# A change to a kernel

A Trainium2 kernel in Tile. Each change is traced through the code before it is run; then its result is given, and at the end why.

## The inputs

From the reference program:

~~~python
D_MODEL = 2048
BATCH = 1
SEQ = 256
DEPTH = 1
DEC_BATCH = 8
DEC_SEQ = 1
PAST_LEN = 256
PAGE_SIZE = 128
N_HEADS = 8
HEAD_DIM = 128
KV_HEADS = 2
HPG = N_HEADS // KV_HEADS
ATTN_DIM = N_HEADS * HEAD_DIM
KV_DIM = KV_HEADS * HEAD_DIM
POOL_DIM = D_MODEL - ATTN_DIM
POOL_WINDOWS = (2, 4, 8, 16)
POOL_GROUPS = len(POOL_WINDOWS)
POOL_GW = POOL_DIM // POOL_GROUPS
POOL_BUF = max(POOL_WINDOWS) - 1
N_BRANCH = 3
PROJ_DIM = ATTN_DIM + 2 * N_BRANCH * KV_DIM + N_BRANCH * N_HEADS + POOL_DIM
ROT_DIM = HEAD_DIM // 4
ROPE_THETA = 500000.0
CMP_LEN = 32
CMP_STRIDE = 16
CMP_HID = HEAD_DIM
SEL_BLOCK = 64
SEL_TOPK = 16
WINDOW = 512
WIN_QBLK = 128
SEL_QBLK = 64
D_FF = 4 * D_MODEL
EPS = 1e-6
SCALE = HEAD_DIM ** -0.5
FORCE_SCORE = 1e4
NEG_INF = -1e30
kernel_name = 'nsa_pool_hybrid_step'
_drawn_inputs = setup_inputs
def setup_inputs(seed: int = 0) -> dict:
    key = jax.random.key(seed)
    ks = jax.random.split(key, 24)
    f32 = jnp.float32
    nrm = lambda k, shape, scale: jax.random.normal(k, shape, f32) * scale
    gain = lambda k: 1.0 + 0.05 * jax.random.normal(k, (DEPTH, D_MODEL), f32)
    n_pages = PAST_LEN // PAGE_SIZE
    n_used = DEC_BATCH * n_pages
    n_phys = n_used + max(1, n_used // 4)
    wb = min(WINDOW, PAST_LEN)
    page_table = jax.random.permutation(ks[5], n_phys)[:n_used].reshape(DEC_BATCH, n_pages).astype(jnp.int32)
    return {
        'x_prompt': nrm(ks[0], (BATCH, SEQ, D_MODEL), 1.0),
        'x_sample': nrm(ks[1], (DEC_BATCH, DEC_SEQ, D_MODEL), 1.0),
        'cache_kv': nrm(ks[2], (DEPTH, n_phys, PAGE_SIZE, 4, KV_HEADS, HEAD_DIM), 1.0),
        'state_win_kv': nrm(ks[3], (DEPTH, DEC_BATCH, wb, 2, KV_HEADS, HEAD_DIM), 1.0),
        'state_pool': nrm(ks[4], (DEPTH, DEC_BATCH, POOL_BUF, POOL_DIM), 1.0),
        'page_table': page_table,
        'norm_mix_pre': gain(ks[6]),
        'w_in': nrm(ks[7], (DEPTH, D_MODEL, PROJ_DIM), D_MODEL ** -0.5),
        'cmp_pos_k': nrm(ks[8], (DEPTH, CMP_LEN, HEAD_DIM), 0.1),
        'cmp_w1_k': nrm(ks[9], (DEPTH, CMP_LEN * HEAD_DIM, CMP_HID), (CMP_LEN * HEAD_DIM) ** -0.5),
        'cmp_w2_k': nrm(ks[10], (DEPTH, CMP_HID, HEAD_DIM), CMP_HID ** -0.5),
        'cmp_pos_v': nrm(ks[11], (DEPTH, CMP_LEN, HEAD_DIM), 0.1),
        'cmp_w1_v': nrm(ks[12], (DEPTH, CMP_LEN * HEAD_DIM, CMP_HID), (CMP_LEN * HEAD_DIM) ** -0.5),
        'cmp_w2_v': nrm(ks[13], (DEPTH, CMP_HID, HEAD_DIM), CMP_HID ** -0.5),
        'pool_w': nrm(ks[14], (DEPTH, POOL_GROUPS, POOL_GW, POOL_GW), POOL_GW ** -0.5),
        'pool_scale': 0.5 + 0.1 * jax.random.normal(ks[15], (DEPTH, POOL_DIM), f32),
        'w_o': nrm(ks[16], (DEPTH, D_MODEL, D_MODEL), D_MODEL ** -0.5),
        'norm_mix_post': gain(ks[17]),
        'norm_mlp_pre': gain(ks[18]),
        'w_up': nrm(ks[19], (DEPTH, D_MODEL, D_FF), D_MODEL ** -0.5),
        'w_down': nrm(ks[20], (DEPTH, D_FF, D_MODEL), D_FF ** -0.5),
        'norm_mlp_post': gain(ks[21]),
    }
def setup_inputs(seed=0):
    import zlib
    import numpy as np
    out = dict(_drawn_inputs(seed))
    spreads = {}
    factors = {'cmp_pos_k': 8.0}
    for name, (base, spread) in spreads.items():
        noise = np.random.default_rng([zlib.crc32(name.encode()), seed]).standard_normal(out[name].shape)
        drawn = base * np.exp(spread * noise) if base else spread * noise
        out[name] = __import__('jax').numpy.asarray(drawn.astype(out[name].dtype))
    for name, factor in factors.items():
        out[name] = (out[name] * factor).astype(out[name].dtype)
    return out
~~~

## The kernel

This version passes the check below. Parts that the changes do not touch are left out, as marked.

~~~python
from contextlib import ExitStack
import numpy as np
import concourse.bass as bass
import concourse.tile as tile
from concourse import mybir
from concourse._compat import with_exitstack
F32 = mybir.dt.float32
F32R = mybir.dt.float32r
I32 = mybir.dt.int32
AF = mybir.ActivationFunctionType
ALU = mybir.AluOpType
AX = mybir.AxisListType
# ... lines 13 to 18 left out
KT = D // 128
# ... lines 20 to 91 left out
def nsa_pool_step(ctx: ExitStack, tc: tile.TileContext, ins, outs):
    nc = tc.nc
    (x_p, x_s, cache, st_win, st_pool, ptab, g_mix_pre, w_in, pos_k, w1_k, w2_k, pos_v, w1_v, w2_v,
# ... lines 95 to 97 left out
    def pool(stack, name, bufs, side="left", **kw):
        return stack.enter_context(tc.tile_pool(name=name, bufs=bufs, side=side, reuse_waits="tile", **kw))
    PS = bass.MemoryType.PSUM
    const = pool(ctx, "const", 1)
    big = pool(ctx, "big", 1)
    wp = pool(ctx, "wp", 3)
    ps_main = pool(ctx, "ps_main", 4, space=PS)
# ... lines 105 to 107 left out
        return ps_main.tile([128, 512], F32, name="pm", tag="pm")
# ... lines 109 to 113 left out
    def C(name, rows=128):
        o, w = _OFF[name]
        return cs[:rows, o:o + w]
    ident = C("ident")
    zst, tst, hst, ast, mst = ExitStack(), ExitStack(), ExitStack(), ExitStack(), ExitStack()
    zp = pool(zst, "zp", 1, side="right")
    tp = pool(tst, "tp", 2, side="right")
    hp = pool(hst, "hp", 1, side="right")
    h_hi = hp.tile([128, KT, T], F32R, name="h_hi")
    h_lo = hp.tile([128, KT, T], F32R, name="h_lo")
    xT = big.tile([128, KT, T], F32, name="xT", tag="X")
    allk = list(range(KT))
    plan, raws, halves = [], {}, {}
    done = {"dma": 0, "conv": 0}
    more = {"from": 0, "to": 0}
    def chunk(src, a, b):
        plan.append((src, a, b))
        return len(plan) - 1
    def dma_to(n):
        while done["dma"] < min(n, len(plan)):
            i = done["dma"]
            src, a, b = plan[i]
            raw = wp.tile([128, 2048], F32, name="raw", tag="raw")
            dst = raw[:, :a * b].rearrange("p (a b) -> p a b", a=a)
            if i == 0:
                for h in range(2):
                    s_ = slice(h * (a // 2), (h + 1) * (a // 2))
                    nc.sync.dma_start(dst[:, s_], src[:, s_])
            else:
                nc.sync.dma_start(dst, src)
            raws[i] = raw
            done["dma"] += 1
    def conv_to(h):
        while done["conv"] <= min(h, 2 * len(plan) - 1):
            i, j = divmod(done["conv"], 2)
            dma_to(i + 1)
            _, a, b = plan[i]
            hw = a * b // 2
# ... lines 152 to 159 stand in the diff
            nc.scalar.activation(wh, r, AF.Copy)
            nc.vector.tensor_tensor(wl, r, wh.bitcast(F32), op=ALU.subtract)
            halves[done["conv"]] = (wh.rearrange("p (a b) -> p a b", b=b), wl.rearrange("p (a b) -> p a b", b=b))
            done["conv"] += 1
            if j == 1:
                dma_to(i + 4)
    def mm3(out, wh, wl, xh, xl, first, last):
        nc.tensor.matmul(out, wh, xh, start=first, stop=False)
        nc.tensor.matmul(out, wh, xl, start=False, stop=False)
        nc.tensor.matmul(out, wl, xh, start=False, stop=last)
# ... lines 170 to 176 stand in the diff
            for h in range(2):
                if before:
                    before(2 * ci + h)
                hh = 2 * c + h
                conv_to(hh + 1)
                wh, wl = halves.pop(hh)
                for m in range(4):
                    s = slice(m * 128, (m + 1) * 128)
                    for k in range(2):
# ... lines 186 to 192 stand in the diff
                    yield
    clock = {"now": 0, "n": 0}
    waiting = []
    def later(d, fn):
        waiting.append((clock["now"] + d, clock["n"], fn))
        clock["n"] += 1
    def tick():
        clock["now"] += 1
        due = sorted(w for w in waiting if w[0] <= clock["now"])
        waiting[:] = [w for w in waiting if w[0] > clock["now"]]
        for _, _, fn in due:
            fn()
    def flush():
        while waiting:
            tick()
    def run(main, fill=None, ratio=1.0):
        acc_ = 0.0
        for _ in main:
            tick()
            acc_ += ratio
            while fill is not None and acc_ >= 1.0:
                acc_ -= 1.0
                if next(fill, "end") == "end":
                    fill = None
    def idle(n):
        for _ in range(n):
            yield
    def chain(*gens):
        for g_ in gens:
            yield from g_
# ... lines 223 to 227 left out
        live = {"a": a, "b": b}
# ... lines 229 to 241 left out
    z_kvw = lin_plan(w_in, 0, 2048, allk)
    z_u0 = lin_plan(w_in, 0, 2584, allk)
    cv = [chunk(w1_v[0, c * 2048:(c + 1) * 2048, :].rearrange("(k p) f -> p k f", p=128), 16, 128) for c in range(2)]
    z_u1 = lin_plan(w_in, 0, 3096, allk)
# ... lines 246 to 249 left out
    o_pool = [lin_plan(w_o, 0, 512 * q, list(range(8, 16))) for q in range(4)]
    o_attn = [lin_plan(w_o, 0, 512 * q, list(range(8))) for q in range(4)]
    NFC = DFF // 128 // FFC
    ups, downs = [], []
    for fc in range(NFC):
        ups.append([lin_plan(w_up, 0, fc * FFC * 128 + 512 * q, allk) for q in range(FFC // 4)])
        downs.append([lin_plan(w_down, fc * FFC * 128, 512 * q, list(range(FFC))) for q in range(4)])
    xr = [big.tile([128, 2, 2, 512], F32, name=f"xr{i}", tag=f"C{i}") for i in range(2)]
    xs_rows = tp.tile([128, 128], F32, name="xs_rows", tag="xs_rows", bufs=1)
    g_rows = tp.tile([72, 128], F32, name="g_rows", tag="g_rows", bufs=1)
    x_pieces = x_p[0].rearrange("(i p) (c f) -> p c i f", p=128, f=512)
    def load_x(c):
        nc.sync.dma_start(xr[c // 2][:, c % 2], x_pieces[:, c])
    def g_load(i):
        gv = (g_mix_pre, g_mix_post, g_mlp_pre, g_mlp_post, pool_sc)[i]
        n = 8 if i == 4 else 16
        nc.sync.dma_start(g_rows[16 * i:16 * i + n, :], gv.rearrange("o (k p) -> (o k) p", p=128))
    load_x(0)
    nc.scalar.dma_start(cs[:, :128], cst[:, :128])
    g_load(0)
    nc.scalar.dma_start(xs_rows, x_s.rearrange("b o (c p) -> (b o c) p", p=128))
    dma_to(1)
    load_x(1)
    dma_to(2)
    load_x(2)
    load_x(3)
    dma_to(3)
    for i in range(1, 5):
        g_load(i)
# ... lines 279 to 284 stand in the diff
    nc.vector.memset(warm, 1.0)
    nc.scalar.activation(warm[:, 0:1], warm[:, 1:2], AF.Sqrt)
    ss = const.tile([128, 10], F32, name="ss")
    nc.vector.memset(ss, 0.0)
    gains = const.tile([128, 72], F32, name="gains")
    g1, g2, g3, g4, gsc = (gains[:, 0:16], gains[:, 16:32], gains[:, 32:48], gains[:, 48:64], gains[:, 64:72])
    def gain_columns(a, b):
        pg = pacc("pP")
        nc.tensor.transpose(pg[:, :b], g_rows[:b, :], ident[:b, :b])
        nc.vector.tensor_copy(gains[:, a:b], pg[:, a:b])
    def x_transposes(j):
        px = pmisc()
        for k in range(2):
            for i in range(2):
                kt = 2 * j + k
                c, f = divmod(kt, 4)
                nc.tensor.transpose(px[:, k * 256 + i * 128:k * 256 + (i + 1) * 128],
                                    xr[c // 2][:, c % 2, i, f * 128:(f + 1) * 128], ident)
        nc.vector.tensor_copy(xT[:, 2 * j:2 * j + 2, 0:SEQ], px.rearrange("p (k t) -> p k t", k=2))
    def x_parts(j):
        for k in range(2):
            kt = 2 * j + k
            nc.scalar.activation(h_hi[:, kt, :], xT[:, kt, :], AF.Copy, scale=g1[:, kt:kt + 1])
        for k in range(2):
            kt = 2 * j + k
            nc.vector.scalar_tensor_tensor(h_lo[:, kt, :], xT[:, kt, :], g1[:, kt:kt + 1],
                                           h_hi[:, kt, :].bitcast(F32), op0=ALU.mult, op1=ALU.subtract)
    def x_squares(c):
        for i in range(2):
            src = xr[c // 2][:, c % 2, i, :]
            nc.scalar.activation(src, src, AF.Square, accum_out=ss[:, 4 * i + c:4 * i + c + 1])
# ... lines 316 to 320 left out
    conv_to(0)
    x_parts(0)
    conv_to(1)
# ... lines 324 to 328 left out
    def rstd_of(dst, src, v):
        a, b = v
        nc.vector.tensor_scalar(a, src, 1.0 / D, EPS, op0=ALU.mult, op1=ALU.add)
# ... lines 332 to 337 left out
    def first_norm():
        nc.scalar.activation(xs_rows, xs_rows, AF.Square, accum_out=ss[:, 8:9])
        s2 = tp.tile([128, 3], F32, name="s2t", tag="s2t", bufs=1)
        nc.vector.memset(s2[:, 2:3], 1.0)
        yield
        pr2 = pmisc()
        nc.tensor.matmul(pr2[:8, 0:1], C("tok16"), ss[:, 8:9], start=True, stop=True)
        nc.vector.tensor_reduce(s2[:, 0:2], ss[:, 0:8].rearrange("p (i c) -> p i c", i=2), axis=AX.X, op=ALU.add)
        nc.vector.tensor_copy(s2[:8, 2:3], pr2[:8, 0:1])
        rstd_of(rtok, s2, (rvs[:, 0, 0:3], rvs[:, 1, 0:3]))
        nc.vector.tensor_scalar(nrtok, rtok, -1.0, None, op0=ALU.mult)
        dg = tp.tile([128, T], F32, name="dg", tag="hx", bufs=1)
        for i in range(3):
            w = 128 if i < 2 else NB
            nc.vector.tensor_scalar(dg[:, i * 128:i * 128 + w], ident[:, :w], rtok[:, i:i + 1], None, op0=ALU.mult)
        yield from idle(3)
        pr = pmisc()
        nc.tensor.matmul(pr[:, :T], ones, dg, start=True, stop=True)
        nc.vector.tensor_copy(rB, pr[:, :T])
        gain_columns(16, 72)
        yield
        nc.gpsimd.tensor_tensor(zc[:, 0:2, :], zc[:, 0:2, :], rB[:, None, :].to_broadcast([128, 2, T]), op=ALU.mult)
        nc.gpsimd.tensor_tensor(zc[:, 2:4, :], zc[:, 2:4, :], rB[:, None, :].to_broadcast([128, 2, T]), op=ALU.mult)
        yield
    zq = [zp.tile([128, 4, T], F32, name=f"zq{i}") for i in range(2)]
    zc = zp.tile([128, 4, T], F32, name="zc")
    kx = zp.tile([128, 2, 16 + T], F32, name="kx")
    zvs = zp.tile([128, 2, T], F32, name="zvs")
    zw = zp.tile([128, 4, T], F32, name="zw")
    def z_evac(dst):
        def f(m, ps):
            nc.vector.tensor_tensor(dst(m), ps[:, :T], rB, op=ALU.mult)
        return f
    half_swap = list(range(16, 32)) + list(range(16))
    cosb, sinb = C("cos", 32), C("sin", 32)
    def rope(v):
        sw = tp.tile([128, 2, T], F32, name="sw", tag="sm", bufs=2)[:32]
# ... lines 375 to 382 left out
    def page_rows(dst, b, page, slot):
        nc.sync.dma_start(dst, cache[0, bass.ds(pages[2 * b + page], 1), :, slot].rearrange("o p g d -> p (o g d)"))
    gw = tp.tile([128, KT, 32], F32, name="gw", tag="gw", bufs=1)
    G = const.tile([128, 3, 24], F32, name="G")
    def gates():
        nc.vector.tensor_tensor(gw, gw, g1[:, :, None].to_broadcast([128, KT, 32]), op=ALU.mult)
        pgt = pmisc()
        for i in range(4):
            for j in range(4):
                nc.tensor.matmul(pgt[32 * j:32 * j + 32, :T], gw[:, 4 * i + j, :], xT[:, 4 * i + j, :],
                                 start=i == 0, stop=i == 3)
            if i % 2:
                yield
        gT = tp.tile([128, T], F32, name="gT", tag="sm", bufs=2)
        nc.vector.tensor_copy(gT, pgt[:, :T])
        yield
        for i, (a, n) in enumerate(((0, 128), (128, 128), (256, 8))):
            pz = pmisc()
            nc.tensor.matmul(pz[:n, :24], gT[:, a:a + n], C("sumsel")[:, :24], start=True, stop=True)
            nc.scalar.activation(G[:n, i, :], pz[:n, :24], AF.Exp, scale=nrtok[:n, i:i + 1])
            nc.vector.tensor_scalar(G[:n, i, :], G[:n, i, :], 1.0, None, op0=ALU.add)
            nc.vector.reciprocal(G[:n, i, :], G[:n, i, :])
            yield
    kcS = zp.tile([128, 256], F32, name="kcS")
    vcR = zp.tile([128, 2, 128], F32, name="vcR")
    vcP = zp.tile([16, 2, 128], F32, name="vcP")
    def split(dst_h, dst_l, src):
        nc.scalar.activation(dst_h, src, AF.Copy)
        nc.vector.tensor_tensor(dst_l, src, dst_h.bitcast(F32), op=ALU.subtract)
    def cmp_tiles():
# ... lines 413 to 419 stand in the diff
        def load():
            b = len(loaded)
            if b < NB:
                rows = tp.tile([128, 2, 256], F32, name="rows", tag="s2", bufs=5)
# ... lines 424 to 431 stand in the diff
        pp = pmisc()
        nc.tensor.transpose(pp[:, :32], pe, ident[:32, :32])
        o = [r[:, :, 288:290].rearrange("p r h -> p h r") for r in (Rh, Rl)]
        split(o[0], o[1], pp[:, :32].rearrange("p (h r) -> p h r", h=2))
        yield
        for b in range(NB):
            load()
            rows = loaded[b]
            pp = pmisc()
            for g in range(2):
                for page in range(2):
                    o = g * 256 + page * 128
                    nc.tensor.transpose(pp[:, o:o + 128], rows[:, page, g * 128:(g + 1) * 128], ident)
            o = [r[:, :, 0:256].rearrange("p r (g x) -> p g x r", g=2)[:, :, 16 * b:16 * b + 16, :] for r in (Rh, Rl)]
            split(o[0], o[1], pp.rearrange("p (g x r) -> p g x r", g=2, r=16))
            yield
    def cmp_prompt(Rh, Rl, zt):
        for g in range(2):
            c0 = 256 + 16 * g
            o = [r[:, :, c0:c0 + 16].rearrange("p r c -> p c r") for r in (Rh, Rl)]
            split(o[0], o[1], zc[:, zt + g, 0:SEQ].rearrange("p (c r) -> p c r", r=16))
            yield
    def cmp_hidden(chunks, Rh, Rl, res):
        ph = pacc("pP")
        for c in range(2):
            for h in range(2):
                hh = 2 * chunks[c] + h
                conv_to(hh + 1)
                wh, wl = halves.pop(hh)
                s = slice(c, c + NCOL)
                for k in range(8):
                    i = 8 * h + k
                    mm3(ph[:, :NCOL], wh[:, k, :], wl[:, k, :], Rh[:, i, s], Rl[:, i, s],
                        c == 0 and i == 0, c == 1 and i == 15)
                    if k == 1:
                        conv_to(hh + 2)
# ... lines 468 to 476 stand in the diff
        nc.vector.tensor_copy(pb, ph[:, 288:289])
        nc.vector.tensor_scalar(hx, ph[:, :288], pb, None, op0=ALU.add)
        k0 = -2.0 * (2.0 / np.pi) ** 0.5
        nc.gpsimd.tensor_tensor(hu, hx, hx, op=ALU.mult)
# ... lines 481 to 493 stand in the diff
            nc.vector.tensor_copy(kcS, po[:, :256])
            nc.vector.tensor_copy(kx[:, :, 0:16], po[:, 256:288].rearrange("p (g c) -> p g c", g=2))
            yield
        else:
            for i in range(2):
                nc.tensor.matmul(po[:, i * 128:(i + 1) * 128], hx[:, i * 128:(i + 1) * 128], w2s,
                                 start=True, stop=True)
            nc.vector.tensor_copy(vcR, po[:, :256].rearrange("p (a d) -> p a d", a=2))
            yield
            po = pmisc()
            for i in range(2):
                nc.tensor.matmul(po[:16, i * 128:(i + 1) * 128], hx[:, 256 + 16 * i:272 + 16 * i], w2s,
                                 start=True, stop=True)
            nc.vector.tensor_copy(vcP, po[:16, :256].rearrange("p (a d) -> p a d", a=2))
            yield
    vrows = zp.tile([128, 2, 4, 128], F32, name="vrows")
    vnew = zp.tile([8, 4, 128], F32, name="vnew")
    def v_rows():
        tiles = [zvs[:, 0, :], zvs[:, 1, :], zw[:, 2, :], zw[:, 3, :]]
        for i in range(3):
            n, s = (128, slice(i * 128, (i + 1) * 128)) if i < 2 else (8, slice(SEQ, T))
            pp = pmisc()
            for m in range(4):
                nc.tensor.transpose(pp[:n, m * 128:(m + 1) * 128], tiles[m][:, s], ident)
            dst = vrows[:, i] if i < 2 else vnew
            nc.vector.tensor_copy(dst, pp[:n].rearrange("p (a d) -> p a d", a=4))
            if i < 2:
                nc.gpsimd.dma_start(kv_p[0, 0, s, 3], dst[:, 0:2, :])
                nc.gpsimd.dma_start(win_p[0, 0, s, 1], dst[:, 2:4, :])
# ... lines 523 to 526 left out
    def k_rows(stage):
        for which in range(2):
            if which == 0:
                tiles = [zc[:, m, :] for m in range(4)]
            else:
                tiles = [kx[:, 0, 16:], kx[:, 1, 16:], zw[:, 0, :], zw[:, 1, :]]
            for i in range(3):
                n, s = (128, slice(i * 128, (i + 1) * 128)) if i < 2 else (8, slice(SEQ, T))
                pp = pmisc()
                for m in range(4):
                    nc.tensor.transpose(pp[:n, m * 128:(m + 1) * 128], tiles[m][:, s], ident)
# ... lines 538 to 556 left out
    sp = tp.tile([128, 1024], F32, name="sp", tag="sp", bufs=1)
    dpart = {}
    def pool_diff(u, q):
        for cc in range(2):
            c = 2 * q + cc
            w = POOLW[c]
            uu = u[:, 2 * cc:2 * cc + 2, :]
            cur, sh = uu, 1
            while sh < w:
                nxt = tp.tile([128, 2, 272], F32, name="nxt", tag="sm", bufs=2)
                lo = 2 * sh - 1
                nc.gpsimd.tensor_tensor(nxt[:, :, lo:272], cur[:, :, lo:272], cur[:, :, lo - sh:272 - sh], op=ALU.add)
                cur = nxt
                sh *= 2
            yield
            pu = pmisc()
            for k in range(2):
                nc.tensor.matmul(pu[:, k * 8:(k + 1) * 8], sp[:120, (2 * c + k) * 128:(2 * c + k + 1) * 128],
                                 C("pw", 120)[:, c * 8:(c + 1) * 8], start=True, stop=True)
            d = tp.tile([128, 2, T], F32, name="d", tag="d", bufs=1)
            nc.vector.scalar_tensor_tensor(d[:, :, SEQ:T], uu[:, :, 272:272 + NB], 1.0 / w - 1.0,
                                           pu[:, :16].rearrange("p (k b) -> p k b", k=2), op0=ALU.mult, op1=ALU.add)
            yield
            nc.vector.scalar_tensor_tensor(d[:, :, 0:SEQ], cur[:, :, 16:272], 1.0 / w, uu[:, :, 16:272],
                                           op0=ALU.mult, op1=ALU.subtract)
            nc.vector.tensor_tensor(d[:, :, 0:16], cur[:, :, 16:32],
                                    C("inv")[:, None, 16 * c:16 * c + 16].to_broadcast([128, 2, 16]), op=ALU.mult)
            nc.vector.tensor_tensor(d[:, :, 0:16], d[:, :, 0:16], uu[:, :, 16:32], op=ALU.subtract)
            dh = tp.tile([128, 2, T], F32R, name="dh", tag="s2", bufs=5)
            dl = tp.tile([128, 2, T], F32R, name="dl", tag="s2", bufs=5)
            split(dh, dl, d)
            dpart[c] = (dh, dl)
            yield
        pp = pmisc()
        for m in range(4):
            nc.tensor.transpose(pp[:23, m * 128:(m + 1) * 128], u[:, m, 16 + 241:16 + T], ident)
        so = tp.tile([128, 512], F32, name="so", tag="d", bufs=1)[:23]
        nc.vector.tensor_copy(so, pp[:23])
        nc.gpsimd.dma_start(pool_p[0, 0, :, q * 512:(q + 1) * 512], so[0:15])
        nc.gpsimd.dma_start(pool_s[0, :, 14, q * 512:(q + 1) * 512], so[15:23])
        yield
    def pool_map(ch, q):
        for cc in range(2):
            c = 2 * q + cc
            hh = 2 * ch + cc
            conv_to(hh + 1)
            wh, wl = halves.pop(hh)
            dh, dl = dpart[c]
            for e in range(2):
                ps = pmain()
                for k in range(2):
                    s = slice(e * 128, (e + 1) * 128)
                    mm3(ps[:, :T], wh[:, k, s], wl[:, k, s], dh[:, k, :], dl[:, k, :], k == 0, k == 1)
                j = 2 * c + e
                def evac(j=j, ps=ps):
                    nc.scalar.activation(cc_hi[:, 8 + j, :], ps[:, :T], AF.Copy, scale=gsc[:, j:j + 1])
                    nc.vector.scalar_tensor_tensor(cc_lo[:, 8 + j, :], ps[:, :T], gsc[:, j:j + 1],
                                                   cc_hi[:, 8 + j, :].bitcast(F32), op0=ALU.mult, op1=ALU.subtract)
                later(1, evac)
                if e == 0:
                    conv_to(hh + 2)
                yield
    def scores(g, i, st):
        w = 128 * (i + 1)
        qs = slice(i * 128, (i + 1) * 128)
        mask = C("mk1") if i else C("mk0")
# ... lines 623 to 636 left out
        for e, kmat, width, mk in ((eS, kx[:, g, 0:16 + w], 16 + w, mask), (None, zw[:, g, 0:w], w, mask[:, 16:])):
# ... lines 638 to 658 left out
        yield from idle(3 if i else 1)
# ... lines 660 to 666 left out
        yield from idle(2)
    def values(g, i, st):
# ... lines 669 to 694 left out
        split(cc_hi[:, 4 * g:4 * g + 4, qs], cc_lo[:, 4 * g:4 * g + 4, qs], o)
        yield
    def prompt_attn():
        prev = None
        for g in range(2):
            for i in range(2):
                st = {}
                a = scores(g, i, st)
                if prev is None:
                    yield from a
                else:
                    yield from merge(a, prev, 14 if i else 10, 10 if not i else 6)
                prev = values(g, i, st)
        yield from prev
    def sample_attn():
# ... lines 710 to 735 left out
        nc.tensor.matmul(pw_[:, :24], C("ohb", 8), G[:8, 2, :], start=True, stop=True)
        gr = ap.tile([128, 2, 24], F32, name="gr", tag="gr", bufs=1)
        nc.vector.tensor_tensor(gr[:, 0, :], pw_[:, :24], C("gsel"), op=ALU.mult)
        nc.vector.tensor_tensor(gr[:, 1, :], pw_[:, :24], C("gselc"), op=ALU.mult)
# ... lines 740 to 755 left out
        nc.vector.tensor_tensor(ec, pS[:64, :256], C("c64", 64), op=ALU.add)
        yield
        yield from soft(ec, 64, 2)
# ... lines 759 to 799 left out
        for br in range(2):
            for g in range(2):
                p0 = 32 * (2 * br + g)
                nc.tensor.matmul(pN[p0:p0 + 32, 0:8], qs[:, 32 * g:32 * g + 32],
                                 zw[:, g, SEQ:T] if br else kx[:, g, 16 + SEQ:], start=True, stop=True)
        es = ap.tile([128, T], F32, name="es_s", tag="es_s", bufs=1)
        nc.scalar.activation(es[:, 0:256], pS[:, 0:256], AF.Copy)
        nc.vector.tensor_tensor(es[:, 256:T], pN[:, 0:8], C("smask"), op=ALU.add)
        yield
        yield from soft(es, 128, 0)
        yield from idle(2)
# ... lines 811 to 841 left out
        pf = pmisc()
        nc.tensor.matmul(pf[:, :64], o1, C("sel1"), start=True, stop=False)
        nc.tensor.matmul(pf[:, :64], oc, C("sel2", 64), start=False, stop=True)
        split(cc_hi[:, 0:8, SEQ:T], cc_lo[:, 0:8, SEQ:T], pf[:, :64].rearrange("p (h b) -> p h b", h=8))
        yield
    u = [None, None]
    def u_tile(q):
        def f(m):
            if m == 0:
                u[q] = tp.tile([128, 4, 16 + T], F32, name="u", tag="u", bufs=1)
                nc.gpsimd.memset(u[q][:, :, 0:16], 0.0)
            return u[q][:, m, 16:16 + T]
        return f
    def z_first(h):
        if h + 2 < KT // 2:
            x_transposes(h + 2)
            x_parts(h + 2)
        if h in (2, 4, 6, 7):
            x_squares((h - 1) // 2)
    def start_loads():
        load_pages()
        nc.gpsimd.memset(gw, 0.0)
        nc.sync.dma_start(gw[:, :, 0:24], w_in[0, :, 2560:2584].rearrange("(k p) f -> p k f", p=128))
        nc.sync.dma_start(sp[:120], st_pool.rearrange("o b j c -> (o b j) c"))
        yield
    def raw_evac(m, ps):
        nc.vector.tensor_copy(zc[:, m, :], ps[:, :T])
    def rope_quantum(v):
        rope(v)
# ... lines 871 to 884 stand in the diff
    run(linear(z_u0, h_hi, h_lo, z_evac(u_tile(0))), fill, 0.6)
    drain(fill)
    res = []
# ... lines 888 to 894 stand in the diff
    fill = chain(idle(2), pool_diff(u[1], 1))
    run(linear(z_q0, h_hi, h_lo, z_evac(lambda m: zq[0][:, m, :])), fill, 0.5)
    drain(fill)
    rope(zq[0][:32, 0:2, :])
    rope(zq[0][:32, 2:4, :])
    run(pool_map(p_1, 1))
    run(linear(z_q1, h_hi, h_lo, z_evac(lambda m: zq[1][:, m, :])))
    rope(zq[1][:32, 0:2, :])
    rope(zq[1][:32, 2:4, :])
    hst.close()
    tst.close()
    mp = pool(ctx, "mp", 1)
    ap = pool(ast, "ap", 2, side="right")
    mT = mp.tile([128, KT, T], F32, name="mT", tag="M")
    qm = ap.tile([128, 2, 288], F32, name="qm", tag="qm", bufs=1)
    nc.gpsimd.memset(qm, 0.0)
    ptm = ap.tile([128, 4, 288], F32, name="ptm", tag="ptm", bufs=1)
    nc.gpsimd.memset(ptm, 0.0)
    def o_first(q):
        def f(m, ps):
            nc.scalar.activation(mT[:, 4 * q + m, :], ps[:, :T], AF.Copy)
        return f
    fill = merge(prompt_attn(), chain(idle(10), sample_attn()), 80, 56)
    run(chain(*[linear(o_pool[q], cc_hi, cc_lo, o_first(q)) for q in range(4)]), fill, 2.3)
    drain(fill)
    nc.scalar.activation(warm[:, 0:1], warm[:, 1:2], AF.Sqrt)
    ast.close()
    tq = pool(ctx, "tq", 3)
    h2p = pool(ctx, "h2p", 1)
    h2h = h2p.tile([128, KT, T], F32R, name="h2h")
    h2l = h2p.tile([128, KT, T], F32R, name="h2l")
    def new_acc(tag):
        a = tq.tile([128, T], F32, name="acc", tag=tag, bufs=1)
        nc.gpsimd.memset(a, 0.0)
        return a
    def square(src):
        sq = tq.tile([128, T], F32, name="sq", tag="sq", bufs=4)
        nc.scalar.activation(sq, src, AF.Square)
        return sq
    def accumulate(a, sq):
# ... lines 935 to 941 stand in the diff
            nc.vector.tensor_tensor(mT[:, j, :], mT[:, j, :], ps[:, :T], op=ALU.add)
            def sq():
                t_ = square(mT[:, j, :])
                if j < KT - 3:
                    later(1, lambda: accumulate(acc0, t_))
                else:
                    last["sq"].append(t_)
            later(1, sq)
        return f
    def feature_norm(parts, b1, b2):
        for i, a in enumerate((0, 128, T - 128)):
            for k, p in enumerate(parts):
                nc.tensor.matmul(b1[:, i:i + 1], p[:, a:a + 128], ones[:, 0:1], start=k == 0, stop=k == len(parts) - 1)
        r = tq.tile([128, 3], F32, name="r", tag="r3")
        rstd_of(r, b1[:, 0:3], (rvs[:, 0, 0:3], rvs[:, 1, 0:3]))
        dg = tq.tile([128, T], F32, name="t_", tag="t_")
        for i in range(3):
            w = 128 if i < 2 else NB
            nc.vector.tensor_scalar(dg[:, i * 128:i * 128 + w], ident[:, 128 - w:], r[:, i:i + 1], None, op0=ALU.mult)
# ... lines 961 to 984 stand in the diff
        if s < KT:
            t_ = tq.tile([128, T], F32, name="t_", tag="t_")
            nc.vector.scalar_tensor_tensor(t_, mT[:, s, :], g2[:, s:s + 1], rB2, op0=ALU.mult, op1=ALU.mult)
            eng = nc.vector if s < 2 or s % 2 else nc.gpsimd
            eng.tensor_tensor(xT[:, s, :], xT[:, s, :], t_, op=ALU.add)
        k = s - 1
        if 0 <= k < KT:
            nc.scalar.activation(h2h[:, k, :], xT[:, k, :], AF.Copy, scale=g3[:, k:k + 1])
            steps[k] = square(xT[:, k, :])
        k = s - 2
        if 0 <= k < KT:
            nc.vector.scalar_tensor_tensor(h2l[:, k, :], xT[:, k, :], g3[:, k:k + 1],
                                           h2h[:, k, :].bitcast(F32), op0=ALU.mult, op1=ALU.subtract)
            accumulate(acc1, steps.pop(k))
    m2 = mp.tile([128, KT, T], F32, name="m2", tag="M")
    rB3 = const.tile([128, T], F32, name="rB3", tag="rB")
    def h2_before(j):
        if j == 0:
            for s_ in range(6):
                h2_step(s_)
        for s_ in (2 * j + 6, 2 * j + 7):
            h2_step(s_)
    def second_norm():
        p2 = pacc("pP")
        yield from feature_norm((acc1,), pacc("pS"), p2)
        nc.vector.tensor_copy(rB3, p2[:, :T])
# ... lines 1011 to 1017 stand in the diff
        for kt in range(0, KT, 2):
            pp = pmisc()
            for k in range(2):
                for i in range(2):
                    nc.tensor.transpose(pp[:, i * 256 + k * 128:i * 256 + (k + 1) * 128],
                                        xT[:, kt + k, i * 128:(i + 1) * 128], ident)
            nc.vector.tensor_copy(rows["y"][:, :, kt * 128:(kt + 2) * 128], pp.rearrange("p (i c) -> p i c", i=2))
            yield
    def shift_rows():
        n = 255 * 512 // 16
        for b in range(NB):
            o = [bass.AP(tensor=t.tensor, offset=t.offset + (b * 256 + r0) * 512, ap=[[n, 16], [1, n]])
                 for t, r0 in ((win_s, 0), (st_win, 1))]
            nc.gpsimd.dma_start(o[0], o[1])
            yield
        nc.gpsimd.dma_start(pool_s[0, :, 0:14, :].rearrange("b j c -> b (j c)"),
                            st_pool[0, :, 1:15, :].rearrange("b j c -> b (j c)"))
        yield
    acc2 = None
    todo = []
    LAST = NFC - 1
    def out_rows():
        while True:
            if todo:
                j = todo.pop(0)
                pp = pmisc()
                for i in range(2):
                    nc.tensor.transpose(pp[:, i * 128:(i + 1) * 128], m2[:, j, i * 128:(i + 1) * 128], ident)
                nc.scalar.activation(rows["o"][:, :, j * 128:(j + 1) * 128],
                                     pp[:, :256].rearrange("p (i c) -> p i c", i=2), AF.Copy)
            yield
    for fc in range(NFC):
        ah = big.tile([128, FFC, T], F32R, name="ah", tag="C0")
        al = big.tile([128, FFC, T], F32R, name="al", tag="C1")
        def a_evac(q):
            def f(m, ps):
                j = 4 * q + m
                t_ = tq.tile([128, T], F32, name="t_", tag="t_")
                nc.vector.scalar_tensor_tensor(t_, ps[:, :T], 0.0, rB3, op0=ALU.max, op1=ALU.mult)
                def parts():
                    sq = square(t_)
# ... lines 1059 to 1063 left out
        fill = None
        for q in range(FFC // 4):
            first = fc == 0 and q == 0
            if first:
                fill = chain(idle(25), second_norm())
            if fc == 0 and q == 1:
                fill = y_rows()
            if fc == 1 and q == 0:
                fill = shift_rows()
            run(linear(ups[fc][q], h2h, h2l, a_evac(q), before=h2_before if first else None), fill,
# ... lines 1074 to 1077 left out
        def d_evac(q):
            def f(m, ps):
# ... lines 1080 to 1084 left out
                if fc == LAST:
                    def sq():
                        t_ = square(m2[:, j, :])
                        if j < KT - 3:
                            later(1, lambda: accumulate(acc2, t_))
                        else:
                            last["sq"].append(t_)
# ... lines 1092 to 1098 left out
        for q in range(4):
            run(linear(downs[fc][q], ah, al, d_evac(q)), rows_fill if fc == LAST else fill, 0.3)
# ... lines 1101 to 1116 left out
    tt = tq.tile([128, 128], F32, name="tt", tag="t_")
# ... lines 1118 to 1139 left out
def kernel(**inputs):
    import concourse.bacc as _bacc
    from concourse.bass_utils import run_bass_kernel_spmd as _run
# ... lines 1143 to 1156 left out
~~~

## The check

Each version is built for the chip and then run in the instruction-level simulator with its race detector on. The run must end, and the outputs must be finite and agree with the reference within bounds. A version can fail by a data race, a semaphore race, a deadlock, NaN or inf, wrong values, a read of memory that it has not written, or a refusal by the build. The simulator fills memory that was never written with NaN and refuses most reads of bytes that still belong to an earlier tile. Tile gives a tile its slot at its first write; tiles of one tag take their slots in the order in which the code first writes them, while other ready work may be reordered; a deadlock over slots is found when the kernel is built. The race detector takes semaphore waits and drains, with what follows from them, as order. Queue order serves between TensorE's matmuls and transposes, except in the row-tile case below; on another engine it does not order a compute instruction's write after an earlier compute instruction's read, whatever the distance. It also counts as data races, when nothing orders them, two engines on one PSUM bank and 32-partition quadrant, reads included; two matmuls from different row tiles of one tiling mode into one bank and quadrant; and two Pool instructions in which different Q7 cores both read or both write the same 16 partitions, the cores being counted from each operand's start partition. A wait on an engine's compute instruction covers its earlier compute instructions. Most reads of SBUF or PSUM bytes last written under another tensor's name are refused, padding included.

## Change 1, to the kernel above

~~~diff
--- before.py
+++ after.py
@@ -152,8 +152,9 @@
             r = raws[i][:, j * hw:(j + 1) * hw]
             h_ = done["conv"]
             if more["from"] <= h_ < more["to"]:
-                wh = more["pool"].tile([128, 1024], F32R, name="wh", tag=f"wh{h_}")[:, :hw]
-                wl = more["pool"].tile([128, 1024], F32R, name="wl", tag=f"wl{h_}")[:, :hw]
+                t_ = more["tiles"][(h_ - more["from"]) // 2]
+                o = 2048 * ((h_ - more["from"]) % 2)
+                wh, wl = t_[:, o:o + hw], t_[:, o + 1024:o + 1024 + hw]
             else:
                 wh = wp.tile([128, 1024], F32R, name="wh", tag="wh")[:, :hw]
                 wl = wp.tile([128, 1024], F32R, name="wl", tag="wl")[:, :hw]
@@ -170,7 +171,7 @@
     def lin_plan(w, row0, col0, order):
         return [(chunk(w[0, row0 + k * 128:row0 + k * 128 + 512, col0:col0 + 512].rearrange("(k p) f -> p k f", p=128),
                        4, 512), k) for k in order[::4]]
-    def linear(chunks, xh, xl, evac, before=None):
+    def linear(chunks, xh, xl, evac, before=None, ahead=True):
         ps = [pmain() for _ in range(4)]
         n = len(chunks)
         for ci, (c, k0) in enumerate(chunks):
@@ -186,7 +187,7 @@
                         kk = k0 + 2 * h + k
                         mm3(ps[m][:, :T], wh[:, k, s], wl[:, k, s], xh[:, kk, :], xl[:, kk, :],
                             ci == 0 and h == 0 and k == 0, ci == n - 1 and h == 1 and k == 1)
-                    if m == 0:
+                    if m == 0 and (ahead or ci < n - 1 or h == 0):
                         conv_to(hh + 2)
                     if ci == n - 1 and h == 1:
                         evac(m, ps[m])
@@ -279,6 +280,10 @@
     pt_i = const.tile([1, 16], I32, name="pt_i")
     nc.sync.dma_start(pt_i, ptab.rearrange("b n -> (b n)")[None, :])
     nc.sync.dma_start(cs[:, 128:], cst[:, 128:])
+    pes = [tp.tile([32, 128], F32, name=f"pe{i}", bufs=1) for i in range(2)]
+    w2t = [tp.tile([128, 128], F32, name=f"w2t{i}", bufs=1) for i in range(2)]
+    for t_, src in ((pes[0], pos_k), (pes[1], pos_v), (w2t[0], w2_k), (w2t[1], w2_v)):
+        nc.sync.dma_start(t_, src[0])
     ones = const.tile([128, 128], F32, name="ones")
     nc.vector.memset(ones, 1.0)
     warm = const.tile([1, 2], F32, name="warm")
@@ -413,7 +418,7 @@
         Rh = big.tile([128, 16, RC], F32R, name="Rh", tag="C0")
         Rl = big.tile([128, 16, RC], F32R, name="Rl", tag="C1")
         return Rh, Rl
-    def cmp_rows(slot, pos_e, Rh, Rl):
+    def cmp_rows(slot, pe, Rh, Rl):
         nc.gpsimd.memset(Rh[:, :, NCOL:RC].bitcast(F32), 0.0)
         nc.gpsimd.memset(Rl[:, :, NCOL:RC].bitcast(F32), 0.0)
         loaded = []
@@ -424,8 +429,6 @@
                 for page in range(2):
                     page_rows(rows[:, page, :], b, page, slot)
                 loaded.append(rows)
-        pe = tp.tile([32, 128], F32, name="pe", tag="pe", bufs=1)
-        nc.sync.dma_start(pe, pos_e[0])
         for _ in range(4):
             load()
         yield from idle(6)
@@ -468,9 +471,7 @@
                     if k % 2:
                         yield
         res.append(ph)
-    def cmp_out(slot, w2, ph):
-        w2s = tp.tile([128, 128], F32, name="w2s", tag="w2s", bufs=1)
-        nc.sync.dma_start(w2s, w2[0])
+    def cmp_out(slot, w2s, ph):
         hx = tp.tile([128, 288], F32, name="hx", tag="hx", bufs=1)
         hu = tp.tile([128, 288], F32, name="hu", tag="hu", bufs=1)
         pb = tp.tile([128, 1], F32, name="pb", tag="pb", bufs=1)
@@ -481,13 +482,13 @@
         nc.gpsimd.tensor_scalar(hu, hu, 0.044715 * k0, k0, op0=ALU.mult, op1=ALU.add)
         nc.gpsimd.tensor_tensor(hu, hu, hx, op=ALU.mult)
         nc.gpsimd.tensor_scalar(hu, hu, 80.0, None, op0=ALU.min)
-        yield from idle(4)
+        yield from idle(5)
         nc.scalar.activation(hu, hu, AF.Exp)
-        yield
+        yield from idle(2)
         nc.vector.tensor_scalar(hu, hu, 1.0, None, op0=ALU.add)
         nc.vector.reciprocal(hu, hu)
         nc.vector.tensor_tensor(hx, hx, hu, op=ALU.mult)
-        yield from idle(2)
+        yield from idle(5)
         po = pmisc()
         if slot == 0:
             nc.tensor.matmul(po[:, :288], w2s, hx, start=True, stop=True)
@@ -871,14 +872,14 @@
         yield
     run(linear(z_kvc, h_hi, h_lo, raw_evac, before=z_first), chain(idle(20), start_loads()), 1.0)
     R = cmp_tiles()
-    fill = chain(first_norm(), rope_quantum(zc[:32, 0:2, :]), cmp_rows(0, pos_k, *R), cmp_prompt(*R, 0))
+    fill = chain(first_norm(), rope_quantum(zc[:32, 0:2, :]), cmp_rows(0, pes[0], *R), cmp_prompt(*R, 0))
     run(linear(z_kvs, h_hi, h_lo, z_evac(lambda m: kx[:, m, 16:] if m < 2 else zvs[:, m - 2, :])), fill, 0.95)
     drain(fill)
     rope(kx[:32, :, 16:])
     res = []
     run(cmp_hidden(ck, *R, res))
     R = cmp_tiles()
-    fill = chain(cmp_out(0, w2_k, res[0]), cmp_rows(1, pos_v, *R), cmp_prompt(*R, 2), gates())
+    fill = chain(cmp_out(0, w2t[0], res[0]), cmp_rows(1, pes[1], *R), cmp_prompt(*R, 2), gates())
     run(linear(z_kvw, h_hi, h_lo, z_evac(lambda m: zw[:, m, :])), fill, 0.6)
     rope(zw[:32, 0:2, :])
     fill = chain(fill, v_rows())
@@ -888,7 +889,7 @@
     run(cmp_hidden(cv, *R, res))
     cc_hi = big.tile([128, KT, T], F32R, name="cc_hi", tag="C0")
     cc_lo = big.tile([128, KT, T], F32R, name="cc_lo", tag="C1")
-    fill = chain(cmp_out(1, w2_v, res[0]), pool_diff(u[0], 0))
+    fill = chain(cmp_out(1, w2t[1], res[0]), pool_diff(u[0], 0))
     run(linear(z_u1, h_hi, h_lo, z_evac(u_tile(1))), fill, 0.7)
     drain(fill)
     run(pool_map(p_0, 0))
@@ -935,7 +936,6 @@
         nc.gpsimd.tensor_tensor(a, a, sq, op=ALU.add)
     acc0, acc1 = new_acc("acc0"), new_acc("acc1")
     last = {"sq": []}
-    xst = ExitStack()
     def o_evac(q):
         def f(m, ps):
             j = 4 * q + m
@@ -961,24 +961,25 @@
         yield
         nc.tensor.matmul(b2[:, :T], ones, dg, start=True, stop=True)
         yield
-    run(chain(*[linear(o_attn[q], cc_hi, cc_lo, o_evac(q)) for q in range(4)]))
+    run(chain(*[linear(o_attn[q], cc_hi, cc_lo, o_evac(q), ahead=q < 3) for q in range(4)]))
+    more["from"] = 2 * ups[0][0][0][0] + 3
+    more["to"] = more["from"] + 4
+    more["tiles"] = [big.tile([128, 4096], F32R, name=f"xc{i}", tag=f"C{i}") for i in range(2)]
     fill = k_rows(lambda: tq.tile([128, 2, T], F32, name="so", tag="so").rearrange("p a b -> p (a b)")[:, :512])
     next(fill)
     tick()
     next(fill)
     flush()
+    conv_to(more["from"])
     pr2 = pacc("pP")
     norm = feature_norm((acc0, *last["sq"]), pacc("pS"), pr2)
     next(norm)
     next(fill)
     next(fill)
+    conv_to(more["from"] + 2)
     drain(norm)
     drain(fill)
     zst.close()
-    more["pool"] = pool(xst, "xc", 1, side="right")
-    more["from"] = 2 * ups[0][0][0][0] + 3
-    more["to"] = more["from"] + 3
-    conv_to(more["to"] - 1)
     rB2 = pr2[:, :T]
     steps = {}
     def h2_step(s):
@@ -1011,7 +1012,6 @@
         yield
     rows = {}
     def y_rows():
-        xst.close()
         yp = pool(ctx, "yp", 1, side="right")
         rows["y"] = yp.tile([128, 2, D], F32, name="yrow")
         rows["o"] = yp.tile([128, 2, D], F32, name="orow")
~~~

### Trace

1. Hunks in order.
- `conv_to`: halves in the `more` range go to slices of `more["tiles"]`.
- `linear`: new `ahead` flag, gating `conv_to(hh + 2)`.
- Preloads: `pes`, `w2t` in `tp`, four `nc.sync` DMAs.
- `cmp_rows`, `cmp_out`: take tiles; their own DMAs go. Idles change 4→5, 1→2, 2→5.
- Calls pass `pes[i]`, `w2t[i]`.
- `xst` and its right-side pool go; `xc0`/`xc1` take tags `C0`/`C1` in `big`, over four halves, the first three converted in two steps.

2. Index arithmetic of the extra halves. Let base = `2 * ups[0][0][0][0]`. Then from = base+3 and to = base+7. Half base+3 gives tile 0, o=0; base+4 gives tile 0, o=2048; base+5 gives tile 1, o=0; base+6 gives tile 1, o=2048. Each takes `wh` at o..o+1024 and `wl` at o+1024..o+2048; the top is 4096, the tile's width. An `ups` chunk is 4×512, so hw is 1024. No two halves overlap. Before the range is set, from = to = 0, so `more["tiles"]` is not looked up.

3. `ahead=q < 3`. `ups[0]` follows `o_attn[3]` in the plan, so the last half of `o_attn[3]` is base-1. At hh = base-2 with m == 0 (h == 0), `conv_to(base)` runs. At hh = base-1, `conv_to(hh + 1)` is `conv_to(base)`, which does nothing, and base+1 is skipped. So base alone is converted before the range is set. `conv_to(more["from"])` then converts base+1 and base+2 into `wp` and base+3 into `xc0`. `wp` has 3 buffers: base, base+1 and base+2 fill them, and the earlier halves were all read by matmuls already traced. `conv_to(from + 2)` adds base+4 and base+5.

4. Who converts base+6 and base+7? In the `ups` linear at hh = base+4, m == 0, `conv_to(base+6)` writes `xc1` at 2048. At hh = base+5, m == 0, `conv_to(base+7)` takes a `wp` slot, whose old holder base has been consumed. Every `halves.pop` finds its entry. The raw chunks stay within three: after chunk i's second half `dma_to(i + 4)` loads i+3 into the slot of i.

5. Could `xc0` overwrite `cc_hi`, or `ah` overwrite `xc0`? `cc_hi` is last read by the `o_attn` matmuls, all traced before the first `xc0` write; `k_rows` reads `zc`, `kx`, `zw`. `ah` comes from `a_evac`, called only when `ci == n - 1 and h == 1`, that is at half base+7, after all m of base+6. Thus readers of `xc0`/`xc1` precede the first writes of `ah`/`al` in code, and the slot hand-over waits for them. Nothing that `xc0` waits for depends on it: the last `o_attn` matmuls need halves already converted. Size: 16 KiB against `cc_hi` at 16·264·4 = 16896 bytes. It fits the existing slot.

6. Removed pool. `xst` held a right-side pool opened after `zst.close()`. Now `yp` opens on the right after that same close, the order of nesting being unharmed. Less space is used there.

7. Preloads: `pes[i]` is [32,128] and `transpose(pp[:, :32], pe, ident[:32, :32])` reads exactly that; `w2t[i]` is [128,128], the stationary or moving operand. All four are written by DMA in full before any read, and last read before `tst.close()`. Do two list members share a slot? `zq` uses the same form, two names and no tag in a one-buffer pool, with both live together; the names differ here too. The loop's `t_` and `src` are not free names of the printed nested functions, each of which binds its own. Space grows 1 KiB per partition; the total cannot be formed, since the width of `cs` and lines 375 to 382 are left out. The visible tiles come to about 196 KiB without `cs`, so some tightness remains.

8. Idle changes: does a longer `cmp_out(1)` push `pool_diff(u[0], 0)` past the first write of `u[1]`? Tag `u` has `bufs=1`. `linear(z_u1)` has 4 chunks × 2 halves × 4 m = 32 yields, and `evac` for m = 0 comes after 28. At ratio 0.7 that is 19.6, so 19 steps of fill. Before, `cmp_out(1)` yielded 4+1+2+2 = 9 times, and the transposes of `u` fell in step 16. Now it yields 5+2+5+2 = 14 times; `pool_diff`'s six yields are 15 to 20 and the transposes are in step 21. So steps 20 and 21, which still read `u[0]`, are traced after `nc.gpsimd.memset(u[q][:, :, 0:16], 0.0)` of `u[1]`.

9. Follow that to the build. The memset of `u[1]` cannot get the slot until `u[0]` is released, and the release needs steps 20 and 21. Do those need anything behind `u[1]`? Step 20 is `scalar_tensor_tensor` into `d`, two `tensor_tensor` and a `split` into `dh`, `dl` of tag `s2`; its inputs are `cur`, `uu` and `C("inv")`. Step 21 transposes `u` into a `pmisc` tile, copies to `so` (tag `d`, free once `split` is done) and stores it. The `s2` slots were held by `rows` and the first `dh`, `dl`: eight `rows` came earlier and are fully read, and four `dh`/`dl` fit in five buffers. None of it reads `u[1]`, or a PSUM tile that an evacuation into `u[1]` must free: the `z_u1` tiles are tag `pm`.

10. So only the memset and four evacuations into `u[1]` stand back; steps 20 and 21 are ready work that may be placed ahead of them, and tag `u` keeps its order of first writes. The four `pm` tiles stay full meanwhile; `pool_map(p_0)` needs them later, but steps 20 and 21 do not wait for `pool_map`. There is no cycle on the printed lines, provided ready work is moved past the blocked memset. Values hold too: `pool_diff` was given the tile `u[0]` itself, and `drain(fill)` comes before `pool_map`.

11. Other idles. In the `z_kvw` run the fill carries over to `chain(fill, v_rows())` and on through `z_u0`, then drains. `u[0]` is the first tile of its tag, so a late fill crosses no slot. `zw` is complete before `v_rows`. `hx` and `hu` of `cmp_out(1)` follow those of `cmp_out(0)`, drained before. The arithmetic between idles is unchanged.

12. Weighing: indices, slots and lifetimes of the extra halves close. The riskiest new access is the late read of `u[0]` in step 21 of the fill, against the one-buffer slot; it closes because nothing in `pool_diff` depends on `u[1]`, and the release is what the memset waits for. Should the builder fail to move that work, a deadlock at build would be met first; lack of space is the lesser worry. The forecast is a pass.

Verdict before the run: it passes the check (chance of passing: 66 in 100).

### Result

The version deadlocked.

~~~text
DeadlockException: Deadlock detected!
Tile u_2159 (needed by I-2160, InstMemset from kernel.py::853) is waiting for a slot of tag 'u' (without tag= or offset=, a tile's tag is its name) of pool 'tp' (bufs=1); all of that tag's slots are held by u_1725.
Tile pm_2199 (needed by I-2200, InstMatmult from kernel.py::168) is waiting for a slot of tag 'pm' (without tag= or offset=, a tile's tag is its name) of pool 'ps_main' (bufs=4); all of that tag's slots are held by pm_1897, pm_1898, pm_1899, pm_1900.
Tile raw_2232 (needed by I-2233, InstDMACopy from kernel.py::143) is waiting for a slot of tag 'raw' (without tag= or offset=, a tile's tag is its name) of pool 'wp' (bufs=3); all of that tag's slots are held by raw_2010, raw_2072, raw_2157.
If the tiles on a line above must be live at the same time, raise bufs= for their tag or give some of them another tag.
  line 1153, in kernel: with tile.TileContext(nc) as tc:
~~~

## Trying a fix

Steps 8 to 10 found the late reads: the 14-yield cmp_out leaves steps 20 and 21 reading u_1725 behind I-2160, the memset of u_2159. The deadlock shows step 10's required reordering did not release it. The remedy is enough fill steps before that memset.

~~~diff
--- before.py
+++ after.py
@@ -891,5 +891,5 @@
     cc_lo = big.tile([128, KT, T], F32R, name="cc_lo", tag="C1")
     fill = chain(cmp_out(1, w2t[1], res[0]), pool_diff(u[0], 0))
-    run(linear(z_u1, h_hi, h_lo, z_evac(u_tile(1))), fill, 0.7)
+    run(linear(z_u1, h_hi, h_lo, z_evac(u_tile(1))), fill, 0.85)
     drain(fill)
     run(pool_map(p_0, 0))
~~~

At 0.85, 28 main yields give 23.8 fill credits. The 21 steps of the fill end by main yield 25, so every read of u[0] is traced before the first evacuation asks for u[1]. All lengthened idles stay. The s2, sm and d tiles keep their order. The remaining risk is a later deadlock or a race around xc0 and xc1, or in left-out lines, that the first fault hid. Chance of passing: 77 in 100.

The patched version passed the check.

The run confirms that the denser fill removes the deadlock and that nothing it hid fails the check; the patched version was not run on a chip. It cures the fault and keeps all of change 1. It gives up some spacing, since fewer matmul yields separate the steps of that fill. Two buffers for tag `u` would be another place to mend, at 4480 bytes more per partition; that was not run, and the printed lines do not show whether the space is there.

## Why change 1 failed

The message gives the rule: the next tile of a one-buffer tag waits until the old tile is released. Before the change, all readers of `u[0]` were written ahead of that request; after it, the readers in steps 20 and 21 of the fill were written behind it. The message does not name what kept those readers from being placed first. The likely closing link is DVE order: the m = 0 evacuation into `u[1]` is written before the `scalar_tensor_tensor` that reads `uu`, and both use `nc.vector`.

On a chip. The build stops while the instructions are being ordered, so no program exists and nothing reaches a chip.

The trace in hindsight. Step 8 found the place and counted 19 against 21 rightly. Step 10 went wrong: "steps 20 and 21 are ready work that may be placed ahead of them". Steps 10 and 12 named that reordering as a condition, yet step 12 held that the late read "closes" and forecast a pass.

Step 9 tested data and slot dependences. It did not set the DVE work side by side: the evacuation of m = 0 into `u[1]` through `z_evac`, then `pool_diff`'s reads of `uu`, both on `nc.vector` in that order. That order was a reason to doubt that the reads would be moved ahead; that it is what held them is inferred.

A smaller slip: by step 20 the `rows` tiles number 16 over two `cmp_rows` calls, not the eight of step 9. The space worry of step 7 did not materialise: the patched version keeps those tiles and passes.

To carry over. When a change adds yields to a filler that reads a one-buffer tile, recount fill steps (yields × ratio) up to the first write of that tag's next tile; do not rely on reordering to rescue readers of the old tile written after it.
